# A change to a kernel

A Trainium2 kernel in raw Bass for eight cores. Each change is traced through the code before it is run; then its result is given, and at the end why.

## The inputs

From the reference program:

~~~python
D_MODEL = 1024
BATCH = 1
SEQ = 1024
DEPTH = 1
N_META = 16
BLOCK_Q = 128
HEAD_DIM = 64
N_HEADS_DIFF = 8
DIFF_V_DIM = 2 * HEAD_DIM
D_QK_DIFF = 2 * N_HEADS_DIFF * HEAD_DIM
D_DIFF = N_HEADS_DIFF * DIFF_V_DIM
N_HEADS_SB = 16
D_SB = N_HEADS_SB * HEAD_DIM
D_FF = 4 * D_MODEL
ROPE_THETA = 10000.0
EPS = 1e-6
IN_SIZES = [D_QK_DIFF, D_QK_DIFF, D_DIFF, D_SB, D_SB, D_SB, D_MODEL, D_MODEL]
D_IN = sum(IN_SIZES)
kernel_name = "hybrid_diffattn_stickbreaking_gated"
_drawn_inputs = setup_inputs
def setup_inputs(seed: int = 0) -> dict:
    key = jax.random.key(seed)
    ks = jax.random.split(key, 16)
    nrm = jax.random.normal
    f32 = jnp.float32
    return {
        "x": nrm(ks[0], (BATCH, SEQ, D_MODEL), f32),
        "meta_tokens": nrm(ks[1], (N_META, D_MODEL), f32),
        "norm_mix_g": 1.0 + 0.02 * nrm(ks[2], (DEPTH, D_MODEL), f32),
        "w_in": nrm(ks[3], (DEPTH, D_MODEL, D_IN), f32) * D_MODEL ** -0.5,
        "lambda_q1": 0.1 * nrm(ks[4], (DEPTH, HEAD_DIM), f32),
        "lambda_k1": 0.1 * nrm(ks[5], (DEPTH, HEAD_DIM), f32),
        "lambda_q2": 0.1 * nrm(ks[6], (DEPTH, HEAD_DIM), f32),
        "lambda_k2": 0.1 * nrm(ks[7], (DEPTH, HEAD_DIM), f32),
        "subln_g": 1.0 + 0.02 * nrm(ks[8], (DEPTH, DIFF_V_DIM), f32),
        "w_out_a": nrm(ks[9], (DEPTH, D_DIFF, D_MODEL), f32) * D_DIFF ** -0.5,
        "w_out_b": nrm(ks[10], (DEPTH, D_SB, D_MODEL), f32) * D_SB ** -0.5,
        "w_out": nrm(ks[11], (DEPTH, D_MODEL, D_MODEL), f32) * D_MODEL ** -0.5,
        "norm_mlp_g": 1.0 + 0.02 * nrm(ks[12], (DEPTH, D_MODEL), f32),
        "w_up": nrm(ks[13], (DEPTH, D_MODEL, D_FF), f32) * D_MODEL ** -0.5,
        "w_down": nrm(ks[14], (DEPTH, D_FF, D_MODEL), f32) * D_FF ** -0.5,
        "norm_final_g": 1.0 + 0.02 * nrm(ks[15], (D_MODEL,), f32),
    }
def setup_inputs(seed=0):
    import zlib
    import numpy as np
    out = dict(_drawn_inputs(seed))
    spreads = {}
    factors = {'norm_mix_g': 3.14,
     'lambda_k1': 4.285,
     'lambda_q2': 4.548,
     'subln_g': 18.262,
     'norm_mlp_g': 10.147,
     'norm_final_g': 22.929}
    for name, (base, spread) in spreads.items():
        noise = np.random.default_rng([zlib.crc32(name.encode()), seed]).standard_normal(out[name].shape)
        drawn = base * np.exp(spread * noise) if base else spread * noise
        out[name] = __import__('jax').numpy.asarray(drawn.astype(out[name].dtype))
    for name, factor in factors.items():
        out[name] = (out[name] * factor).astype(out[name].dtype)
    return out
~~~

## The kernel

This version passes the check below. Parts that the changes do not touch are left out, as marked.

~~~python
from contextlib import ExitStack
import itertools
import math
import numpy as np
import concourse.bass as bass
from concourse import mybir
F32 = mybir.dt.float32
F32R = mybir.dt.float32r
ALU = mybir.AluOpType
ACT = mybir.ActivationFunctionType
AXX = mybir.AxisListType.X
CORES = 8
P = 128
BANK = 512
D = 1024
KT = D // P
META = 16
LOW_AT = 32
SEQ = 1024
L = META + SEQ
ROWS = SEQ // CORES
HD = 64
UNITS = 8
D_FF = 4 * D
EPS = 1e-6
LAM_INIT = 0.8 - 0.6 * math.exp(-0.3 * 0)
SCALE = 1.0 / math.sqrt(HD)
NEG = -1.0e30
ROPE_THETA = 10000.0
K_CHUNKS = [(0, 352), (352, 344), (696, 344)]
KEY_TILES = SEQ // P + 1
TILE_GROUP = 3
GROUPS = KEY_TILES // TILE_GROUP
SLOT = KT * P
UNIT_SLOTS = 6
S_Q, S_KA, S_KB, S_V = 0, 2, 3, 4
GATE_PRODUCTS = 2 * D // BANK
GATE_SLOTS = 4
FIRST_GATE = UNITS * UNIT_SLOTS
N_SLOTS = FIRST_GATE + GATE_PRODUCTS * GATE_SLOTS
RAW, RING = 3, 4
GATE_RAW = RAW + 2
EARLY = 4
LOADS_BEHIND = {1: (0, 1), 3: (2,), 5: (3,)}
SPLITS_BEHIND = {0: (0, 1), 2: (2,), 3: (3,)}
FIRST_ORDER = (4, 5, 2, 3, 0, 1)
FIRST_PLACES = {4: 2, 5: 3}
SLOT_BEHIND = {4: 2, 5: 3, 6: 4, 7: 5, 8: 0, 9: 1}
FIRST_SLOTS = {i: n for n, i in enumerate(FIRST_ORDER)}
P_Q, P_KA, P_KB, P_V, PRODUCTS = 0, 1, 4, 7, 16
WIDE = 4 * BANK
RAW2, RING2 = 8, 4
HEADS = ("A0", "A1", "B0", "B1")
SCORE_BUF = {"A0": 0, "A1": 1, "B0": 2, "B1": 1}
REST_BUF = {"B0": 3, "B1": 4}
TURN_BUF = {"A": 0, "B0": 2, "B1": 1}
GATE_ITEMS = {
# ... lines 58 to 61 left out
LAST_VALUES = 13
PE_FIRST = {
# ... lines 64 to 67 left out
PE_SECOND = {
# ... lines 69 to 88 left out
PE_LATER = {
# ... lines 90 to 102 left out
    (15, 1): [("turn", "u", "A", 2), ("values", "u", "A", 1)],
}
def pe_table(u):
    return {0: PE_FIRST, 1: PE_SECOND}.get(u, PE_LATER)
def pe_items():
    for u in range(UNITS):
        for p in itertools.product(range(PRODUCTS), range(2)):
            for kind, whose, what, g in pe_table(u).get(p, []):
                yield u, p, kind, u if whose == "u" else u - 1, what, g
    for n, items in GATE_ITEMS.items():
        for kind, what, g in items:
            yield UNITS, (n, 1), kind, UNITS - 1, what, g
ITEMS = list(pe_items())
TURN_NO = {(w, x, g): n for n, (_, _, k, w, x, g) in enumerate([i for i in ITEMS if i[2] == "turn"])}
PROB_NO = {k: n for n, k in enumerate([k for k in TURN_NO if k[1] != "q"])}
VALUE_NO = {(w, x, g): n for n, (_, _, k, w, x, g) in enumerate([i for i in ITEMS if i[2] == "values"])}
FIRST_PRODUCTS = [P_V, P_V + 1, P_V + 2, P_KA, P_KB, P_V + 3, P_KA + 1, P_KB + 1, P_V + 4, P_KA + 2, P_KB + 2, P_V + 5, P_Q, *range(P_V + 6, PRODUCTS)]
TOKENS_FOR = {P_KA: 3, P_KB: 3, P_KA + 1: 6, P_KB + 1: 6, P_KA + 2: 8, P_KB + 2: 8, P_Q: KEY_TILES} | {P_V + t: t for t in range(KEY_TILES)}
TURN_BEHIND = {P_V: 2, P_V + 1: 3, P_V + 2: 4, P_KA: 5, P_KB: 6, P_V + 3: 7, P_KB + 1: 8, P_V + 4: 9}
ORDER = [(0, p) for p in FIRST_PRODUCTS] + [(u, p) for u in range(1, UNITS) for p in range(PRODUCTS)]
ORDER += [(UNITS, g) for g in range(GATE_PRODUCTS)]
PRODUCT_NO = {k: n for n, k in enumerate(ORDER)}
def key_col(t):
    return 0 if t == 0 else META + P * (t - 1)
def words(ap):
    return ap.bitcast(F32)
class Scratch:
    def __init__(self, nc):
        self.nc, self.ctx, self.used = nc, ExitStack(), []
    def __enter__(self):
        return self
    def __exit__(self, *a):
        if self.used and a[0] is None:
            self.nc.clear_and_free_semaphores(self.used)
            self.nc.all_engine_barrier()
        return self.ctx.__exit__(*a)
    def free_memory(self):
        self.ctx.close()
    def sb(self, name, shape, dt=F32):
        return self.ctx.enter_context(self.nc.sbuf_tensor(name, shape, dt))
    def sem(self, name):
        self.used.append(self.nc.alloc_semaphore(name))
        return self.used[-1]
    def sems(self, name, n):
        return [self.sem(f"{name}{i}") for i in range(n)]
class RowSlots:
    def __init__(self, s, first_low, first_raw, table_high, first_high, gates, raws, ob):
        def stacks(x):
            return [x[:, 2 * b:2 * b + 2, :].rearrange("p h c -> p (h c)")[:, 0:WIDE] for b in range(2)]
        self.gates = [gates[:, g, :] for g in range(2)]
        self.high = [table_high[:, :, :].rearrange("p t c -> p (t c)")[:, 0:WIDE], first_high[:, :]]
        self.low = stacks(first_low)
        self.first_raw, self.raw = stacks(first_raw), [raws[:, i, :] for i in range(RAW2 - 2)]
        self.ob = [ob[:, i, 0:D] for i in (0, 3)]
        self.first_loaded, self.raw_loaded = s.sems("f_first_loaded", 2), s.sems("f_raw_loaded", RAW2)
        self.hi_done, self.lo_done = s.sem("f_w_hi_done"), s.sem("f_w_lo_done")
        self.ob_hi_done, self.ob_lo_done = s.sem("f_ob_hi_done"), s.sem("f_ob_lo_done")
        self.x_loaded = s.sem("f_x_loaded")
    def place(self, n):
        return self.first_raw[n] if n < 2 else self.raw[(n - 2) % RAW2]
    def sem(self, n):
        return self.first_loaded[n] if n < 2 else self.raw_loaded[(n - 2) % RAW2]
    def loaded(self, n):
        return self.sem(n), 16 if n < 2 else 16 * ((n - 2) // RAW2 + 1)
def stage_attend(nc, block, s, ps, a, hn_hi, hn_lo, outs, o_ssum, o_gain, tables_at, k_all, att, x_rows, minus_half, ident, rows):
    cos, sin = tables_at[:, 0, :], tables_at[:, 1, :]
    hq_hi, hq_lo = s.sb("hq_hi", [P, KT, ROWS], F32R), s.sb("hq_lo", [P, KT, ROWS], F32R)
    w_raw = s.sb("w_raw", [P, RAW, SLOT])
    w_hi, w_lo = s.sb("w_hi", [P, RING, SLOT], F32R), s.sb("w_lo", [P, RING, SLOT], F32R)
    k_stack = [[k_all[:, 2 * b + h, :] for h in range(2)] for b in range(2)]
    rope = s.sb("rope", [P, 4, K_CHUNKS[0][1]])
    mask = s.sb("mask", [P, L + 1])
    v = s.sb("v", [P, KEY_TILES, 4, 2, HD], F32R)
    at = s.sb("at", [P, 2, 2, TILE_GROUP * P], F32R)
    q_twice = s.sb("q_twice", [P, 4, 2, HD])
    cos_q, sin_q = s.sb("cos_q", [P, HD]), s.sb("sin_q", [P, HD])
    qt_hi, qt_lo = s.sb("qt_hi", [P, 4 * P], F32R), s.sb("qt_lo", [P, 4 * P], F32R)
    o_part = s.sb("o_part", [P, 2, P])
    q_raw, q_sin = (o_part[:, i, :].rearrange("p (h c) -> p h c", h=2) for i in range(2))
    ones = s.sb("ones", [P, 1])
    mx, neg_max, z_sum = s.sb("mx", [P, 2]), s.sb("neg_max", [P, 2]), s.sb("z_sum", [P, 2])
    z_inv, z_coef = s.sb("z_inv", [P, 2]), s.sb("z_coef", [P, 1])
    n_ssum, n_rstd = s.sb("n_ssum", [P, KEY_TILES + 1]), s.sb("n_rstd", [P, KEY_TILES + 1])
    lam_in = s.sb("lam_in", [P, 4, HD])
    lam_s, neg_lam = s.sb("lam_s", [P, 8]), s.sb("neg_lam", [P, 1])
    x_loaded, g_loaded, squared = s.sems("x_loaded", KEY_TILES + 1), s.sem("g_loaded"), s.sem("squared")
    mean_eps, rooted = s.sem("mean_eps"), s.sem("rooted")
    scaled, n_turned = s.sem("scaled"), s.sem("n_turned")
    n_hi_done, n_lo_done = s.sem("n_hi_done"), s.sem("n_lo_done")
    ident_zeroed, ident_made, zeroed = s.sem("ident_zeroed"), s.sem("ident_made"), s.sem("zeroed")
    tables, q_tables, lam_loaded = s.sem("tables"), s.sem("q_tables"), s.sem("lam_loaded")
    lam_step, lam_exp = s.sem("lam_step"), s.sem("lam_exp")
    w_loaded = s.sems("w_loaded", GATE_RAW)
    w_hi_done, w_lo_done, w_used = s.sem("w_hi_done"), s.sem("w_lo_done"), s.sem("w_used")
    q_done, ka_done, kb_done, v_done = s.sem("q_done"), s.sem("ka_done"), s.sem("kb_done"), s.sem("v_done")
    q_copied, ka_copied = s.sem("q_copied"), s.sem("ka_copied")
    q_step, q_roped = s.sem("q_step"), s.sem("q_roped")
    swapped = s.sems("swapped", 2)
    sin_done, cos_done, ka_added = s.sem("sin_done"), s.sem("cos_done"), s.sem("ka_added")
    ka_hi_done, ka_lo_done = s.sem("ka_hi_done"), s.sem("ka_lo_done")
    kb_hi_done, kb_lo_done = s.sem("kb_hi_done"), s.sem("kb_lo_done")
    v_hi_done, v_lo_done = s.sem("v_hi_done"), s.sem("v_lo_done")
    meta_stacked, meta_shifted, meta_summed = s.sem("meta_stacked"), s.sem("meta_shifted"), s.sem("meta_summed")
    scored, masked, maxed, shifted = s.sem("scored"), s.sem("masked"), s.sem("maxed"), s.sem("shifted")
    exped, z_inverted, z_coefed, mixed = s.sem("exped"), s.sem("z_inverted"), s.sem("z_coefed"), s.sem("mixed")
    split_b, scanned, taken = s.sem("split_b"), s.sem("scanned"), s.sem("taken")
    turned, t_hi_done, t_lo_done = s.sem("turned"), s.sem("t_hi_done"), s.sem("t_lo_done")
    valued, o_parted, o_summed, o_squared = s.sem("valued"), s.sem("o_parted"), s.sem("o_summed"), s.sem("o_squared")
    b_folded, b_shifted, b_summed = s.sem("b_folded"), s.sem("b_shifted"), s.sem("b_summed")
    gate_done, gate_copied = s.sem("gate_done"), s.sem("gate_copied")
    S_BANKS, T_BANK, O_BANK = (4, 5, 6), 3, 7
    N_BANKS = ((6, 7), (4, 5))
# ... lines 215 to 221 left out
    def norm_place(t):
        return (0, ROWS) if t == "q" else (0, META) if t == "meta" else (META + t * P, P)
    def normed(n, low, half):
        t = norm_tiles[n]
        c0, m = norm_place(t)
        return ((hq_hi, hq_lo) if t == "q" else (hn_hi, hn_lo))[low][:, half * 4:half * 4 + 4, c0:c0 + m]
    def product_no(u, p):
        return PRODUCT_NO[u, p]
    def slot_no(u, i):
        return UNIT_SLOTS * u + (i if u else FIRST_SLOTS[i])
    def raw(n):
        at, before = (n % RAW, 0) if n < FIRST_GATE else ((n - FIRST_GATE) % GATE_RAW, FIRST_GATE)
        count = (n - before) // (GATE_RAW if before else RAW) + 1 + (before // RAW if at < RAW else 0)
        place = w_raw[:, at, :] if at < RAW else (rope[:, :, :].rearrange("p a c -> p (a c)"), mask)[at - RAW][:, 0:SLOT]
        return place, w_loaded[at], 16 * count
    def place(n):
        return FIRST_PLACES.get(n, n % RING)
    def slot_used(n):
        if n >= FIRST_GATE:
            g, i = divmod(n - FIRST_GATE, GATE_SLOTS)
            return (gate_done, g + 1) if i == GATE_SLOTS - 1 else (w_used, 2 * UNITS + (GATE_SLOTS - 1) * g + i + 1)
        u, i = divmod(n, UNIT_SLOTS)
        if u == 0:
            i = FIRST_ORDER[i]
        return {S_Q: (w_used, 2 * u + 1), S_Q + 1: (q_done, u + 1), S_KA: (ka_done, 3 * u + 3), S_KB: (kb_done, 3 * u + 3),
                S_V: (w_used, 2 * u + 2), S_V + 1: (v_done, KEY_TILES * (u + 1))}[i]
    def head_a(x):
        return ps[:, O_BANK, 0:2 * P].rearrange("p (h x c) -> p h x c", h=2, x=2)[:, :, x, :]
    def fold_place(h):
        return junk[:, (2 * h) * P:(2 * h + 1) * P], junk[0:HD, (2 * h + 1) * P:(2 * h + 2) * P]
    def value_sums(u, t):
        return meta_sum if u and t == 0 else ps[0:META if t == 0 else P, product_no(u, P_V + t) % 3, 0:2 * P]
    def hi(slot, k, n):
        return w_hi[:, place(slot), k * n:(k + 1) * n]
    def lo(slot, k, n):
        return w_lo[:, place(slot), k * n:(k + 1) * n]
    def rotate_queries(engine, u):
        s2 = sin_q[:, :].rearrange("p (x c) -> p x c", x=2)
# ... lines 260 to 269 left out
    def _(sp):
        def load_x(n):
            t = norm_tiles[n]
            src = a["x_rows"] if t == "q" else a["meta_tokens"] if t == "meta" else a["x"][t * P:(t + 1) * P, :]
            sp.dma_start(x_bufs[n][0:norm_place(t)[1], :], src).then_inc(x_loaded[n], 16)
        def load_w(n):
# ... lines 276 to 281 left out
            elif n >= RAW:
                sp.wait_ge(w_lo_done, n + 1 - (GATE_RAW if n >= FIRST_GATE + RAW else RAW))
            sp.dma_start(raw(n)[0], a["w_units"][FIRST_ORDER[n] if n < UNIT_SLOTS else n]).then_inc(raw(n)[1], 16)
        load_x(1)
# ... lines 286 to 304 left out
        def swap(u, c):
            j, n = 3 * u + c, K_CHUNKS[c][1]
            sp.wait_ge(ka_copied, j + 1)
            for q in range(4):
                o, i = 32 * q, 32 * (q ^ 1)
                sp.dma_start(rope[o:o + 32, 2 + j % 2, 0:n], rope[i:i + 32, j % 2, 0:n]).then_inc(swapped[j % 2], 16)
# ... lines 311 to 329 left out
        def load_row_slot(n):
            sp.dma_start(rows.place(n), a["w_rows"][n]).then_inc(rows.sem(n), 16)
        for n in range(FIRST_GATE + 3, N_SLOTS):
            load_w(n)
# ... lines 334 to 343 left out
    def _(pe):
# ... lines 345 to 370 left out
        def queries(u, half):
            out = ps[:, product_no(u, P_Q) % 3, 0:2 * P]
            slot = slot_no(u, S_Q) + half
            pe.wait_ge(w_lo_done, slot + 1)
            for k in range(4 * half, 4 * half + 4):
                x_hi, x_lo = hq_hi[:, k, :], hq_lo[:, k, :]
# ... lines 377 to 380 left out
        def gate_slot(n):
# ... lines 382 to 384 left out
            out, slot = ps[:, product_no(UNITS, g) % 3, :], FIRST_GATE + n
            pe.wait_ge(w_lo_done, slot + 1)
            for j in range(2):
                k = 2 * i + j
# ... lines 389 to 393 left out
        def keys(u, b, c, half):
# ... lines 395 to 397 left out
            if c == 0:
                pe.wait_ge(w_lo_done, slot + 1)
            for k in range(4 * half, 4 * half + 4):
                x_hi, x_lo = hn_hi[:, k, k0:k0 + n], hn_lo[:, k, k0:k0 + n]
# ... lines 402 to 406 left out
        def values(u, t, half):
# ... lines 408 to 410 left out
            if t == 0:
                pe.wait_ge(w_lo_done, slot + 1)
            if u == 1 and t == 0 and half == 0:
                pe.wait_ge(meta_stacked, 2)
# ... lines 415 to 523 left out
    def _(act):
        def square(n):
            m = norm_place(norm_tiles[n])[1]
            act.wait_ge(x_loaded[n], 16)
            if n:
                act.wait_ge(squared, n)
            act.activation(junk[0:m, :], x_bufs[n][0:m, :], ACT.Square, accum_out=n_ssum[0:m, n:n + 1]).then_inc(squared, 1)
        def tokens_high(n):
            m = norm_place(norm_tiles[n])[1]
            for half in range(2):
                act.wait_ge(n_turned, 2 * n + half + 1)
                act.activation(normed(n, 0, half),
                               ps[:, N_BANKS[n % 2][half], :].rearrange("p (k c) -> p k c", c=P)[:, :, 0:m],
                               ACT.Copy).then_inc(n_hi_done, 1)
        def split(n):
            if n >= N_SLOTS:
                return
            act.wait_ge(*raw(n)[1:])
            if n >= RING:
                act.wait_ge(*slot_used(SLOT_BEHIND.get(n, n - RING)))
            act.activation(w_hi[:, place(n), :], raw(n)[0], ACT.Copy).then_inc(w_hi_done, 1)
        def copy_queries(u):
            act.wait_ge(q_done, u + 1)
# ... lines 547 to 553 left out
        def open_gates(g):
            act.wait_ge(gate_done, g + 1)
            act.wait_ge(ka_added, 3 * UNITS)
            dst = rows.gates[g // 2][:, (g % 2) * BANK:(g % 2 + 1) * BANK]
            act.activation(dst, ps[:, product_no(UNITS, g) % 3, :], ACT.Sigmoid).then_inc(gate_copied, 1)
        def copy_keys(u, c):
            j, n = 3 * u + c, K_CHUNKS[c][1]
            act.wait_ge(ka_done, j + 1)
            if j >= 2:
                act.wait_ge(ka_lo_done, j - 1)
            act.activation(rope[:, j % 2, 0:n], ps[:, product_no(u, P_KA + c) % 3, 0:n], ACT.Copy).then_inc(ka_copied, 1)
        def keys_a_high(u, c):
            j, (k0, n) = 3 * u + c, K_CHUNKS[c]
            act.wait_ge(ka_added, j + 1)
            if u:
                act.wait_ge(scored, 3 * (len(HEADS) * (u - 1) + 2))
            act.activation(k_stack[0][0][0:HD, k0:k0 + n], rope[0:HD, j % 2, 0:n], ACT.Copy)
            act.activation(k_stack[0][1][HD:P, k0:k0 + n], rope[HD:P, j % 2, 0:n], ACT.Copy).then_inc(ka_hi_done, 1)
        def keys_b_high(u, c):
            j, (k0, n) = 3 * u + c, K_CHUNKS[c]
            act.wait_ge(kb_done, j + 1)
            if u:
                act.wait_ge(scored, 3 * len(HEADS) * u)
            bank = ps[:, product_no(u, P_KB + c) % 3, 0:n]
            act.activation(k_stack[1][0][0:HD, k0:k0 + n], bank[0:HD, :], ACT.Copy)
            act.activation(k_stack[1][1][HD:P, k0:k0 + n], bank[HD:P, :], ACT.Copy).then_inc(kb_hi_done, 1)
        def meta_shift(u):
            act.wait_ge(v_done, KEY_TILES * u + 1)
            if u > 1:
                act.wait_ge(meta_summed, u - 1)
            act.activation(meta_low, ps[LOW_AT:LOW_AT + META, product_no(u, P_V) % 3, 0:2 * P], ACT.Copy).then_inc(meta_shifted, 1)
# ... lines 585 to 606 left out
        def exp(u, h):
            act.wait_ge(shifted, 2 * u + h + 1)
            act.activation(att[:, h, :], att[:, h, :], ACT.Exp, bias=neg_max[:, h:h + 1],
                           accum_out=z_sum[:, h:h + 1]).then_inc(exped, 1)
        def sigmoids(u, head):
            z, rest = SCORE_BUF[head], REST_BUF[head]
            act.wait_ge(masked, 3 * (len(HEADS) * u + HEADS.index(head) + 1))
            if head == "B1" and u:
                act.wait_ge(taken, 2 * u)
            act.activation(att[:, rest, :], att[:, z, :], ACT.Sigmoid, scale=-1.0).then_inc(split_b, 1)
            act.wait_ge(split_b, 4 * u + (1 if head == "B0" else 3))
            act.activation(att[:, z, :], att[:, z, :], ACT.Sigmoid).then_inc(split_b, 1)
        def shift_b(u, h):
            whole, low = fold_place(h)
            act.wait_ge(b_folded, 2 * u + h + 1)
            if u:
                act.wait_ge(b_summed, 2 * (u - 1) + h + 1)
            act.activation(low, whole[HD:P, :], ACT.Copy).then_inc(b_shifted, 1)
        def out_part(u):
            act.wait_ge(b_folded, 2 * u + 2)
            act.wait_ge(q_roped, min(u + 2, UNITS))
            if u:
                act.wait_ge(o_summed, u)
            act.activation(o_part[:, 0, :].rearrange("p (h c) -> p h c", c=HD), head_a(1), ACT.Copy, scale=z_inv[:, 0:1]).then_inc(o_parted, 1)
# ... lines 631 to 643 left out
        def rows_high(n):
            act.wait_ge(*rows.loaded(n))
            if n == 0:
                act.wait_ge(ka_added, 3 * UNITS)
            else:
                act.wait_ge(v_done, KEY_TILES * UNITS)
            act.activation(rows.high[n], rows.place(n), ACT.Copy).then_inc(rows.hi_done, 1)
        def ob_high(g):
            act.wait_ge(b_summed, 8 * (g + 1))
            if g == 0:
                act.wait_ge(turned, TURN_NO[UNITS - 1, "A", GROUPS - 1] + 1)
            act.activation(rows.ob[0][:, g * BANK:(g + 1) * BANK], outs[:, 1, g * BANK:(g + 1) * BANK], ACT.Copy).then_inc(rows.ob_hi_done, 1)
        def out_square(u):
            act.wait_ge(o_summed, u + 1)
            act.activation(o_part[:, 0, :], outs[:, 0, u * P:(u + 1) * P], ACT.Square, accum_out=o_ssum[:, u:u + 1]).then_inc(o_squared, 1)
# ... lines 659 to 802 left out
    def _(dve):
        def scale(n):
            m = norm_place(norm_tiles[n])[1]
            dve.wait_ge(rooted, n + 1)
            dve.scalar_tensor_tensor(out=x_bufs[n][0:m, :], in0=x_bufs[n][0:m, :], scalar=n_rstd[0:m, n:n + 1],
                                     in1=gain[0:m, :], op0=ALU.mult, op1=ALU.mult).then_inc(scaled, 1)
        def tokens_low(n):
            m = norm_place(norm_tiles[n])[1]
            for half in range(2):
                dve.wait_ge(n_hi_done, 2 * n + half + 1)
                dve.tensor_tensor(normed(n, 1, half),
                                  ps[:, N_BANKS[n % 2][half], :].rearrange("p (k c) -> p k c", c=P)[:, :, 0:m],
                                  normed(n, 0, half), ALU.subtract).then_inc(n_lo_done, 1)
        def split(n):
            if n >= N_SLOTS:
                return
            dve.wait_ge(w_hi_done, n + 1)
            dve.tensor_tensor(w_lo[:, place(n), :], raw(n)[0], w_hi[:, place(n), :], ALU.subtract).then_inc(w_lo_done, 1)
        def times_cos(u, c):
            j, (k0, n) = 3 * u + c, K_CHUNKS[c]
            dve.wait_ge(swapped[j % 2], 64 * (j // 2 + 1))
            dve.tensor_tensor(rope[:, j % 2, 0:n], rope[:, j % 2, 0:n], cos[:, k0:k0 + n], ALU.mult).then_inc(cos_done, 1)
        def add_sin(u, c):
            j, n = 3 * u + c, K_CHUNKS[c][1]
            dve.wait_ge(sin_done, j + 1)
            dve.wait_ge(cos_done, j + 1)
            dve.tensor_tensor(rope[:, j % 2, 0:n], rope[:, j % 2, 0:n], rope[:, 2 + j % 2, 0:n], ALU.add).then_inc(ka_added, 1)
        def stack_low(b, src, k0, n):
            for h in range(2):
                own, other = slice(h * HD, (h + 1) * HD), slice((1 - h) * HD, (2 - h) * HD)
                stack = k_stack[b][h]
                last = dve.tensor_tensor(stack[other, k0:k0 + n], src[own, :], stack[own, k0:k0 + n], ALU.subtract)
            return last
        def keys_a_low(u, c):
            j, (k0, n) = 3 * u + c, K_CHUNKS[c]
            dve.wait_ge(ka_hi_done, j + 1)
            stack_low(0, rope[:, j % 2, 0:n], k0, n).then_inc(ka_lo_done, 1)
        def keys_b_low(u, c):
            j, (k0, n) = 3 * u + c, K_CHUNKS[c]
            dve.wait_ge(kb_hi_done, j + 1)
            stack_low(1, ps[:, product_no(u, P_KB + c) % 3, 0:n], k0, n).then_inc(kb_lo_done, 1)
        def meta_add(u):
            dve.wait_ge(meta_shifted, u)
            if u > 1:
                dve.wait_ge(v_hi_done, KEY_TILES * (u - 1) + 1)
                dve.wait_ge(v_lo_done, KEY_TILES * (u - 1) + 1)
            dve.tensor_tensor(meta_sum, ps[0:META, product_no(u, P_V) % 3, 0:2 * P], meta_low, ALU.add).then_inc(meta_summed, 1)
        def values_low(u, t):
            m = META if t == 0 else P
            dve.wait_ge(v_hi_done, KEY_TILES * u + t + 1)
            dve.tensor_tensor(v[0:m, t, :, 1, :], value_sums(u, t).rearrange("p (b c) -> p b c", c=HD),
                              v[0:m, t, :, 0, :], ALU.subtract).then_inc(v_lo_done, 1)
        def turned_low(u, what, g):
            dve.wait_ge(t_hi_done, TURN_NO[u, what, g] + 1)
            if what == "q":
                dve.tensor_tensor(qt_lo[:, :], ps[:, T_BANK, :], qt_hi[:, :], ALU.subtract).then_inc(t_lo_done, 1)
                return
            ring = PROB_NO[u, what, g] % 2
            dve.tensor_tensor(at[:, ring, 1, :], ps[:, T_BANK, 0:TILE_GROUP * P], at[:, ring, 0, :], ALU.subtract).then_inc(t_lo_done, 1)
        def add_mask(u, head):
            no, strict = len(HEADS) * u + HEADS.index(head), int(head[0] == "B")
            buf = SCORE_BUF[head]
            if u and head == "A1":
                dve.wait_ge(turned, TURN_NO[u - 1, "B1", GROUPS - 1] + 1)
            if u and head == "A0":
                dve.wait_ge(taken, 2 * u)
            if u and head == "B0":
                dve.wait_ge(turned, TURN_NO[u - 1, "B0", GROUPS - 1] + 1)
            if head == "B1":
                dve.wait_ge(mixed, u + 1)
            for c, (k0, n) in enumerate(K_CHUNKS):
                dve.wait_ge(scored, 3 * no + c + 1)
                dve.scalar_tensor_tensor(out=att[:, buf, k0:k0 + n], in0=ps[:, S_BANKS[c], 0:n], scalar=SCALE,
                                         in1=mask[:, strict + k0:strict + k0 + n], op0=ALU.mult, op1=ALU.add).then_inc(masked, 1)
        def row_max(u, h):
            dve.wait_ge(masked, 3 * (len(HEADS) * u + h + 1))
            dve.reduce_max(mx[:, h:h + 1], att[:, h, :], AXX).then_inc(maxed, 1)
            dve.wait_ge(maxed, 2 * u + h + 1)
            dve.tensor_scalar(neg_max[:, h:h + 1], mx[:, h:h + 1], -1.0, None, ALU.mult).then_inc(shifted, 1)
        def mix(u):
            dve.wait_ge(exped, 2 * u + 2)
            dve.reciprocal(z_inv[:, :], z_sum[:, :]).then_inc(z_inverted, 1)
            dve.wait_ge(z_inverted, u + 1)
            dve.tensor_scalar(z_coef[:, :], z_inv[:, 1:2], z_sum[:, 0:1], neg_lam[:, 0:1], ALU.mult, ALU.mult).then_inc(z_coefed, 1)
            dve.wait_ge(z_coefed, u + 1)
            dve.scalar_tensor_tensor(out=att[:, 0, :], in0=att[:, 1, :], scalar=z_coef[:, 0:1], in1=att[:, 0, :],
                                     op0=ALU.mult, op1=ALU.add).then_inc(mixed, 1)
        def scan(u, head):
            no = 2 * u + (0 if head == "B0" else 1)
            dve.wait_ge(split_b, 2 * no + 2)
            r = att[:, REST_BUF[head], :][:, ::-1]
            dve.tensor_tensor_scan(r, r, ones[:, 0:1].broadcast_to([P, L]), 1.0, ALU.mult, ALU.mult).then_inc(scanned, 1)
        def out_sum(u):
            dve.wait_ge(o_parted, u + 1)
            dve.scalar_tensor_tensor(out=outs[:, 0, u * P:(u + 1) * P].rearrange("p (h c) -> p h c", c=HD), in0=head_a(0), scalar=z_inv[:, 0:1],
                                     in1=o_part[:, 0, :].rearrange("p (h c) -> p h c", c=HD), op0=ALU.mult, op1=ALU.add).then_inc(o_summed, 1)
        def fold_b(u, h):
            whole, _ = fold_place(h)
            dve.wait_ge(valued, VALUE_NO[u, f"B{h}", GROUPS - 1] + 1)
            if u:
                dve.wait_ge(b_shifted, 2 * (u - 1) + h + 1)
                dve.wait_ge(b_summed, 2 * (u - 1) + h + 1)
            dve.tensor_reduce(whole, ps[:, O_BANK, 2 * P:4 * P].rearrange("p (x c) -> p c x", x=2), AXX, ALU.add).then_inc(b_folded, 1)
        def rows_low(n):
            dve.wait_ge(rows.hi_done, n + 1)
            dve.tensor_tensor(rows.low[n], rows.place(n), rows.high[n], ALU.subtract).then_inc(rows.lo_done, 1)
        def ob_low(g):
            dve.wait_ge(rows.ob_hi_done, g + 1)
            if g == 0:
                dve.wait_ge(taken, 2 * UNITS - 1)
            dve.tensor_tensor(rows.ob[1][:, g * BANK:(g + 1) * BANK], outs[:, 1, g * BANK:(g + 1) * BANK], rows.ob[0][:, g * BANK:(g + 1) * BANK],
                              ALU.subtract).then_inc(rows.ob_lo_done, 1)
        def sum_b(u, h):
            whole, low = fold_place(h)
            dve.wait_ge(b_shifted, 2 * u + h + 1)
            dve.tensor_tensor(outs[h * HD:(h + 1) * HD, 1, u * P:(u + 1) * P], whole[0:HD, :], low, ALU.add).then_inc(b_summed, 1)
        def values_phase(u):
            add_mask(u, "A1")
            row_max(u, 1)
            values_low(u, 2)
            values_low(u, 3)
            add_mask(u, "B0")
            values_low(u, 4)
            mix(u)
            values_low(u, 5)
            add_mask(u, "B1")
            scan(u, "B0")
            values_low(u, 6)
            turned_low(u, "A", 0)
            values_low(u, 7)
            if u == UNITS - 1:
                rows_low(0)
            turned_low(u, "A", 1)
            values_low(u, 8)
        dve.memset(ones[:, :], 1.0).then_inc(zeroed, 1)
        dve.memset(words(v[:, 0, :, :, :].rearrange("p h x c -> p (h x c)")), 0.0).then_inc(zeroed, 1)
        dve.memset(minus_half[:, :], -0.5).then_inc(zeroed, 1)
        dve.memset(words(meta_stack[:, :, :].rearrange("p k c -> p (k c)")), 0.0).then_inc(zeroed, 1)
        dve.wait_ge(g_loaded, 16)
        for n in range(len(norm_tiles)):
            scale(n)
            if n:
                tokens_low(n - 1)
                for slot in SPLITS_BEHIND.get(n - 1, ()):
                    split(slot)
            if 3 <= n <= 5:
                values_low(0, n - 3)
            elif n == 7:
                keys_b_low(0, 0)
                values_low(0, 3)
            elif n == 8:
                dve.wait_ge(tables, 4 * 16)
                dve.tensor_scalar(o_gain[:, :], o_gain[:, :], 1.0 - LAM_INIT, None, ALU.mult)
                dve.wait_ge(zeroed, 4)
                times_cos(0, 0)
                add_sin(0, 0)
            elif n == 9:
                keys_b_low(0, 1)
                keys_a_low(0, 0)
        tokens_low(9)
        values_low(0, 4)
        times_cos(0, 1)
        add_sin(0, 1)
        split(4)
        keys_a_low(0, 1)
        times_cos(0, 2)
        keys_b_low(0, 2)
        add_sin(0, 2)
        split(5)
        keys_a_low(0, 2)
        values_low(0, 5)
        dve.wait_ge(lam_loaded, 64)
        for n in range(2):
            dve.tensor_tensor(lam_in[:, 2 * n, :], lam_in[:, 2 * n, :], lam_in[:, 2 * n + 1, :], ALU.mult).then_inc(lam_step, 1)
            dve.wait_ge(lam_step, 2 * n + 1)
            dve.reduce_sum(lam_s[:, n:n + 1], lam_in[:, 2 * n, :], AXX).then_inc(lam_step, 1)
        dve.wait_ge(lam_exp, 1)
        dve.tensor_scalar(lam_s[:, 4:5], lam_s[:, 2:3], LAM_INIT, None, ALU.add).then_inc(lam_step, 1)
        dve.wait_ge(lam_step, 5)
        dve.tensor_tensor(neg_lam[:, :], lam_s[:, 3:4], lam_s[:, 4:5], ALU.subtract).then_inc(lam_step, 1)
        dve.wait_ge(lam_step, 6)
        dve.wait_ge(q_tables, 2 * 16)
        rotate_queries(dve, 0)
        split(slot_no(1, S_Q))
        values_low(0, 6)
        turned_low(0, "q", 0)
        split(slot_no(1, S_Q + 1))
# ... lines 990 to 1047 left out
            split(first + S_V)
            turned_low(w, "B0", 1)
            times_cos(u, 0)
            turned_low(u, "q", 0)
            add_sin(u, 0)
            split(first + S_V + 1)
            keys_a_low(u, 0)
            turned_low(w, "B0", 2)
            times_cos(u, 1)
            add_sin(u, 1)
            split(first + UNIT_SLOTS)
            turned_low(w, "B1", 0)
            fold_b(w, 0)
            keys_a_low(u, 1)
            keys_b_low(u, 0)
            times_cos(u, 2)
            add_sin(u, 2)
            sum_b(w, 0)
            turned_low(w, "B1", 1)
            keys_b_low(u, 1)
            keys_a_low(u, 2)
            keys_b_low(u, 2)
            turned_low(w, "B1", 2)
            split(first + UNIT_SLOTS + 1)
            add_mask(u, "A0")
            meta_add(u)
            row_max(u, 0)
            fold_b(w, 1)
            values_low(u, 0)
            values_low(u, 1)
            out_sum(w)
            sum_b(w, 1)
            values_phase(u)
        w, first = UNITS - 1, FIRST_GATE
        turned_low(w, "A", 2)
        split(first + 2)
        split(first + 3)
        for n in range(N_SLOTS - FIRST_GATE):
            if n == 7:
                fold_b(w, 0)
            for kind, what, group in GATE_ITEMS.get(n, []):
                if kind == "turn":
                    turned_low(w, what, group)
            if n == 0:
                scan(w, "B1")
            split(first + n + RING)
            if n == 6:
                ob_low(0)
            if n == 8:
                sum_b(w, 0)
            if n == LAST_VALUES:
                fold_b(w, 1)
                out_sum(w)
            if n == LAST_VALUES + 1:
                sum_b(w, 1)
                rows_low(1)
                ob_low(1)
    @block.gpsimd
    def _(pool):
        def rstd(n):
            m = norm_place(norm_tiles[n])[1]
            pool.wait_ge(squared, n + 1)
            pool.tensor_scalar(n_ssum[0:m, n:n + 1], n_ssum[0:m, n:n + 1], 1.0 / D, EPS, ALU.mult, ALU.add).then_inc(mean_eps, 1)
            pool.wait_ge(mean_eps, n + 1)
            pool.tensor_tensor(n_rstd[0:m, n:n + 1], n_ssum[0:m, n:n + 1], minus_half[0:m, 0:1], ALU.pow).then_inc(rooted, 1)
        def times_sin(u, c):
            j, (k0, n) = 3 * u + c, K_CHUNKS[c]
            pool.wait_ge(swapped[j % 2], 64 * (j // 2 + 1))
            pool.tensor_tensor(rope[:, 2 + j % 2, 0:n], rope[:, 2 + j % 2, 0:n], sin[:, k0:k0 + n], ALU.mult).then_inc(sin_done, 1)
        def take(u, head):
            z, rest = SCORE_BUF[head], REST_BUF[head]
            pool.wait_ge(scanned, 2 * u + (1 if head == "B0" else 2))
            pool.tensor_tensor(att[:, z, 0:L - 1], att[:, z, 0:L - 1], att[:, rest, 1:L], ALU.mult).then_inc(taken, 1)
        pool.memset(ident[:, :], 0.0).then_inc(ident_zeroed, 1)
        pool.wait_ge(ident_zeroed, 1)
        pool.affine_select(out=ident[:, :], in_=ident[:, :], pattern=[[-1, P]], compare_op=ALU.not_equal,
                           fill=1.0, base=0, channel_multiplier=1).then_inc(ident_made, 1)
        pool.wait_ge(zeroed, 3)
        for n in range(len(norm_tiles) - 1):
            rstd(n)
        pool.wait_ge(tables, 4 * 16)
        times_sin(0, 0)
        rstd(len(norm_tiles) - 1)
        times_sin(0, 1)
        times_sin(0, 2)
        pool.wait_ge(q_tables, 2 * 16)
        rotate_queries(pool, 1)
        times_sin(1, 0)
        take(0, "B0")
        times_sin(1, 1)
        take(0, "B1")
        times_sin(1, 2)
        take(1, "B0")
        for u in range(2, UNITS + 1):
            if u < UNITS:
                rotate_queries(pool, u)
            take(u - 1, "B1")
            if u < UNITS:
                for c in range(len(K_CHUNKS)):
                    times_sin(u, c)
                take(u, "B0")
    return gate_done, gate_copied, masked, o_squared, t_lo_done
def stage_finish(nc, block, s, ps, a, outs, o_ssum, o_gain, x_rows, minus_half, ident, rows, attended, out, stored):
    gate_done, gate_copied, masked, o_squared, last_lo_done = attended
    gates = rows.gates
    FC = D_FF // BANK
    def halves(x, g):
        return [("half", x, g, 0), ("half", x, g, 1)]
    def turn_of(x, g):
        return [("turn", x, g, 0)]
    steps = halves("ub", 0) + [("half", "ub", 1, 0)] + turn_of("oa", 0) + turn_of("oa", 1) + [("half", "ub", 1, 1)] + halves("ua", 0)
    steps += [("half", "ua", 1, 0)] + turn_of("m", 0) + [("half", "ua", 1, 1), ("half", "wo", 0, 0)] + turn_of("m", 1)
    steps += [("half", "wo", 1, 0), ("half", "wo", 0, 1), ("front", "wo", 1, 1)] + turn_of("hm", 0) + [("half", "wo", 1, 1)]
    steps += [("front", "up", 0, 0)] + turn_of("hm", 1) + [("half", "up", 0, 0), ("half", "up", 1, 0), ("half", "up", 0, 1), ("half", "up", 1, 1)]
    steps += [("half", "up", 2, 0)] + turn_of("r", 0) + [("half", "up", 2, 1)]
    for f in range(1, FC):
        steps += halves("up", f + 1) if 1 < f < FC - 1 else []
        steps += [("half", "dn", f - 1, 0)] + turn_of("r", f) + [("half", "dn", f - 1, 1)]
    steps += halves("dn", FC - 1)
    fronts = {t[1:] for t in steps if t[0] == "front"}
    turn_no = {t[1:3]: n for n, t in enumerate([t for t in steps if t[0] == "turn"])}
    using = [t[1:] for t in steps if t[0] == "half"]
    slot_of = {t: n for n, t in enumerate(using)}
    product_no = {t[:2]: n for n, t in enumerate([t for t in using if t[0] != "dn" and t[2] == 0])}
    N = len(using)
    ROWS_OF = {"ub": "ob", "ua": "oa", "wo": "m", "up": "hm"}
    T_BANKS, D_BANKS = (4, 5), (6, 7)
    w_hi, w_lo = s.sb("f_hi", [P, RING2 - 2, WIDE], F32R), s.sb("f_lo", [P, RING2 - 2, WIDE], F32R)
    more_raw = s.sb("f_raw", [P, 2, WIDE])
    last_gain, gain = s.sb("f_last_gain", [P, D]), s.sb("f_gain", [P, D])
    merged = s.sb("f_merged", [P, D])
    high = rows.high + [w_hi[:, i, :] for i in range(2)]
    low = rows.low + [w_lo[:, i, :] for i in range(2)]
    rows.raw.extend(more_raw[:, i, :] for i in range(2))
    o_mean, o_rstd = s.sb("f_o_mean", [P, UNITS]), s.sb("f_o_rstd", [P, UNITS])
    y = merged
    ssum, rstd = s.sb("f_ssum", [P, 2]), s.sb("f_rstd", [P, 2])
    relu, r = s.sb("f_relu", [P, 2, BANK]), s.sb("f_r", [P, 2, BANK])
    gated = r[:, 0, :]
    wide = {x: [s.sb(f"f_{x}t{i}", [P, n * P], F32R) for i in range(2)] for x, n in (("oa", KT), ("r", KT))}
    wide["ob"] = wide["m"] = rows.ob
    wide["hm"] = wide["oa"]
    w_hi_done, w_lo_done, w_used = rows.hi_done, rows.lo_done, s.sem("f_w_used")
    gain_loaded, last_gain_loaded = s.sem("f_gain_loaded"), s.sem("f_last_gain_loaded")
    o_meaned, o_inverted, o_normed = s.sem("f_o_meaned"), s.sem("f_o_inverted"), s.sem("f_o_normed")
    ob_lo_done = rows.ob_lo_done
    turned, hi_done, lo_done = s.sem("f_turned"), s.sem("f_hi_done"), s.sem("f_lo_done")
    done, emptied = s.sem("f_done"), s.sem("f_emptied")
    merged_done, added, relued = s.sem("f_merged_done"), s.sem("f_added"), s.sem("f_relued")
    squared, meaned, rooted, inverted, normed = (s.sem("f_squared"), s.sem("f_meaned"), s.sem("f_rooted"),
                                                 s.sem("f_inverted"), s.sem("f_normed"))
    source = {"oa": outs[:, 0, :], "m": merged[:, :], "hm": y[:, :]}
    slot_used, count = [], 0
    def splits_behind(at):
        if at + 1 < len(steps) and steps[at + 1][0] == "turn":
            return []
        first = at
        while steps[first][0] == "turn":
            first -= 1
        if steps[first][0] == "front":
            return []
        return [slot_of[steps[first][1:]] + RING2]
    for x, g, i in using:
        last = x != "dn" and i == 1
        count += not last
        slot_used.append((done, product_no[x, g] + 1) if last else (w_used, count))
    wo = slot_of["wo", 0, 0] + RING2
    LOW_SPLITS = {("ub", 0, 1): (), ("oa", 1, 0): (5, 6), ("ua", 0, 0): (), ("ua", 0, 1): (8,), ("m", 0, 0): (9,), ("ua", 1, 1): (10,),
                  ("m", 1, 0): (11, 12), ("wo", 1, 0): (), ("wo", 0, 1): (wo + 1,), ("wo", 1, 1): (wo + 2,), ("up", 0, 0): (wo + 3, wo + 4)}
    def high_part(n):
        return high[n % RING2]
    def low_part(n):
        return low[n % RING2]
    def split_done(n):
        return w_lo_done, n + 1
    def turned_rows(x, g, i):
        c = g % 2 * BANK
        return wide[x][i][:, c:c + BANK]
    @block.sync
    def _(sp):
        def load_w(n):
            if n >= RAW2 + 2:
                sp.wait_ge(*split_done(n - RAW2))
            sp.dma_start(rows.place(n), a["w_rows"][n]).then_inc(rows.sem(n), 16)
        sp.wait_ge(gate_done, GATE_PRODUCTS)
        for n in range(RAW2, N):
            load_w(n)
            if n == RAW2 + 1:
                sp.dma_start(gain[:, :], a["norm_mlp_g"].broadcast_to([P, D])).then_inc(gain_loaded, 16)
        sp.dma_start(last_gain[:, :], a["norm_final_g"].broadcast_to([P, D])).then_inc(last_gain_loaded, 16)
        for half in range(2):
            c = slice(half * BANK, (half + 1) * BANK)
            sp.wait_ge(normed, half + 3)
            sp.dma_start(out[:, c], y[:, c]).then_inc(stored, 16)
        sp.wait_ge(stored, 32)
    @block.tensor
    def _(pe):
        def turn(x, g):
            no = turn_no[x, g]
            if no >= 2:
                pe.wait_ge(lo_done, no - 1)
            else:
                pe.wait_ge(masked, 3 * len(HEADS) * UNITS)
            if x == "oa":
                pe.wait_ge(o_normed, 1)
            elif x == "m":
                pe.wait_ge(merged_done, g + 1)
            elif x == "hm":
                pe.wait_ge(normed, g + 1)
            elif x == "r":
                pe.wait_ge(emptied, product_no["up", g] + 1)
            src = r[:, g % 2, :] if x == "r" else source[x][:, g * BANK:(g + 1) * BANK]
            for i in range(4):
                mm = pe.transpose(ps[:, T_BANKS[no % 2], i * P:(i + 1) * P], src[:, i * P:(i + 1) * P], ident[:, :])
            mm.then_inc(turned, 1)
        def half(x, g, i, tiles4):
            slot = slot_of[x, g, i]
            x_high, x_low = high_part(slot), low_part(slot)
            if x == "dn":
                bank, rows, tiles = ps[:, D_BANKS[i], :], "r", g
                first, last = g == 0, g == FC - 1
            else:
                bank, rows, tiles = ps[:, product_no[x, g] % 4, :], ROWS_OF[x], i
                first, last = i == 0, i == 1
                if first and product_no[x, g] >= 4:
                    pe.wait_ge(emptied, product_no[x, g] - 3)
                elif first and product_no[x, g] == 3:
                    pe.wait_ge(last_lo_done, len(TURN_NO))
                elif first:
                    pe.wait_ge(gate_copied, 2 + product_no[x, g])
            if x == "ub" and g == 0:
                pe.wait_ge(ob_lo_done, tiles + 1)
            elif g == 0 or x == "dn" or rows == "hm":
                pe.wait_ge(lo_done, turn_no[rows, tiles] + 1)
            if slot == slot_of["dn", 0, 0]:
                pe.wait_ge(squared, 1)
            pe.wait_ge(*split_done(slot))
            x_hi, x_lo = turned_rows(rows, tiles, 0), turned_rows(rows, tiles, 1)
            for k in tiles4:
                kc, wc = slice(k * P, (k + 1) * P), slice(k * BANK, (k + 1) * BANK)
                pe.matmul(bank, x_hi[:, kc], x_low[:, wc], start=(first and k == 0), stop=False)
                pe.matmul(bank, x_lo[:, kc], x_high[:, wc], start=False, stop=False)
                mm = pe.matmul(bank, x_hi[:, kc], x_high[:, wc], start=False, stop=(last and k == 3))
            if tiles4[-1] == 3:
                mm.then_inc(slot_used[slot][0], 1)
        for kind, x, g, i in steps:
            if kind == "turn":
                turn(x, g)
            elif kind == "front":
                half(x, g, i, (0, 1))
            else:
                half(x, g, i, (2, 3) if (x, g, i) in fronts else (0, 1, 2, 3))
    @block.scalar
    def _(act):
        def split(n):
            if n >= N:
                return
            act.wait_ge(*rows.loaded(n))
            if n >= RING2:
                act.wait_ge(*slot_used[n - RING2])
            else:
                act.wait_ge(gate_done, GATE_PRODUCTS)
            act.activation(high_part(n), rows.place(n), ACT.Copy).then_inc(w_hi_done, 1)
        def high(x, g):
            no, dst = turn_no[x, g], turned_rows(x, g, 0)
            act.wait_ge(turned, no + 1)
            if x == "m":
                act.wait_ge(done, product_no["ub", 1] + 1)
            if x == "hm":
                act.wait_ge(done, product_no["ua", 1] + 1)
            if x == "r" and g >= 2:
                act.wait_ge(*slot_used[slot_of["dn", g - 2, 1]])
            if x == "oa":
                act.activation(dst, ps[:, T_BANKS[no % 2], :], ACT.Copy, scale=o_gain[:, 0:1]).then_inc(hi_done, 1)
            else:
                act.activation(dst, ps[:, T_BANKS[no % 2], :], ACT.Copy).then_inc(hi_done, 1)
        def row_norm(n):
            act.wait_ge(added, 2 * n + 2)
            junk = ps[:, 6 - 6 * n:8 - 6 * n, :].rearrange("p b c -> p (b c)")
            if n:
                act.wait_ge(emptied, len(product_no))
            act.activation(junk, x_rows[:, :], ACT.Square, accum_out=ssum[:, n:n + 1]).then_inc(squared, 1)
        def rectify(f):
            no = product_no["up", f]
            act.wait_ge(done, no + 1)
            if f >= 2:
                act.wait_ge(emptied, no - 1)
            if f == 0:
                act.wait_ge(inverted, 1)
            act.activation(relu[:, f % 2, :], ps[:, no % 4, :], ACT.Relu, scale=rstd[:, 0:1]).then_inc(relued, 1)
        for n in range(2, RING2):
            split(n)
        for at, (kind, x, g, i) in enumerate(steps):
            if kind == "front":
                continue
            if kind == "turn":
                high(x, g)
                if x == "hm" and g == 1:
                    row_norm(0)
            elif x == "up" and i == 1:
                rectify(g)
            for n in splits_behind(at):
                split(n)
        row_norm(1)
    @block.vector
    def _(dve):
        def split(n):
            if n >= N:
                return
            dve.wait_ge(w_hi_done, n + 1)
            dve.tensor_tensor(low_part(n), rows.place(n), high_part(n), ALU.subtract).then_inc(w_lo_done, 1)
        def low(x, g):
            no, dst, hi = turn_no[x, g], turned_rows(x, g, 1), turned_rows(x, g, 0)
            dve.wait_ge(hi_done, no + 1)
            if x == "oa":
                dve.scalar_tensor_tensor(out=dst, in0=ps[:, T_BANKS[no % 2], :], scalar=o_gain[:, 0:1], in1=hi,
                                         op0=ALU.mult, op1=ALU.subtract).then_inc(lo_done, 1)
            else:
                dve.tensor_tensor(dst, ps[:, T_BANKS[no % 2], :], hi, ALU.subtract).then_inc(lo_done, 1)
        def empty(x, g):
            no = product_no[x, g]
# ... lines 1369 to 1394 left out
        def row_mean(n):
            dve.wait_ge(squared, n + 1)
            dve.tensor_scalar(ssum[:, n:n + 1], ssum[:, n:n + 1], 1.0 / D, EPS, ALU.mult, ALU.add).then_inc(meaned, 1)
        def row_inverse(n, of):
            dve.reciprocal(rstd[:, n:n + 1], of[:, n:n + 1]).then_inc(inverted, 1)
        def row_scale(n, row_gain, c):
            dve.scalar_tensor_tensor(out=y[:, c], in0=x_rows[:, c], scalar=rstd[:, n:n + 1], in1=row_gain[:, c],
                                     op0=ALU.mult, op1=ALU.mult).then_inc(normed, 1)
# ... lines 1403 to 1407 left out
        for at, (kind, x, g, i) in enumerate(steps):
            if kind == "front":
                continue
            if kind == "turn":
                low(x, g)
                if x == "hm" and g == 1:
                    row_mean(0)
# ... lines 1415 to 1430 left out
    @block.gpsimd
    def _(pool):
        pool.wait_ge(o_squared, UNITS)
        pool.tensor_scalar(o_mean[:, :], o_ssum[:, :], 1.0 / P, EPS, ALU.mult, ALU.add).then_inc(o_meaned, 1)
        pool.wait_ge(o_meaned, 1)
        pool.tensor_tensor(o_rstd[:, :], o_mean[:, :], minus_half[:, :], ALU.pow).then_inc(o_inverted, 1)
        pool.wait_ge(meaned, 2)
        pool.tensor_tensor(rstd[:, 1:2], ssum[:, 1:2], minus_half[:, 0:1], ALU.pow).then_inc(rooted, 1)
def build(nc, a, out):
    with ExitStack() as keep, Scratch(nc) as s:
        def kept(name, shape, dt=F32):
            return keep.enter_context(nc.sbuf_tensor(name, shape, dt))
        ps = keep.enter_context(nc.psum_tensor("banks", [P, 8, BANK], F32))
# ... lines 1444 to 1446 left out
        with ExitStack() as first:
            tables = first.enter_context(nc.sbuf_tensor("tables", [P, 2, L], F32))
        table_high = kept("table_high", [P, 2, L], F32R)
        with ExitStack() as first:
            first_raw = first.enter_context(nc.sbuf_tensor("first_raw", [P, 4, L], F32))
        k_all = kept("k_stack", [P, 4, L], F32R)
        with ExitStack() as first:
            att = first.enter_context(nc.sbuf_tensor("att", [P, 5, L], F32))
        ob = kept("ob", [P, 5, L], F32R)
        with ExitStack() as first:
            hn_hi, hn_lo = (first.enter_context(nc.sbuf_tensor(x, [P, KT, L], F32R)) for x in ("hn_hi", "hn_lo"))
        gates, first_high, raws = kept("gates", [P, 2, D]), kept("first_high", [P, WIDE], F32R), kept("raws", [P, RAW2 - 2, WIDE])
        kept("hn_rest", [P, 2 * KT * L - RAW2 * WIDE])
        rows = RowSlots(s, k_all, first_raw, table_high, first_high, gates, raws, ob)
# ... lines 1461 to 1464 left out
def rope_tables():
    inv = (np.float32(ROPE_THETA) ** (-np.arange(0, HD, 2, dtype=np.float32) / np.float32(HD))).astype(np.float32)
    ang = inv[:, None] * np.arange(L, dtype=np.float32)[None, :]
    cos, sin = np.cos(ang).astype(np.float32), np.sin(ang).astype(np.float32)
    return np.concatenate([cos] * 4, axis=0), np.concatenate([-sin, sin, -sin, sin], axis=0)
# ... lines 1470 to 1484 left out
    def wide(w, k0, c0):
        return w[k0 * P:(k0 + 4) * P, c0:c0 + BANK].reshape(4, P, BANK).transpose(1, 0, 2).reshape(P, WIDE)
    def product(w, c):
        return [wide(w, k0, c * BANK) for k0 in (0, 4)]
# ... lines 1489 to 1495 left out
def kernel(**inputs):
# ... lines 1497 to 1520 left out
    aps = {k[3:]: nc.dram_tensor(k, y.shape, F32, kind="ExternalInput").ap() for k, y in maps[0].items()}
    out = nc.dram_tensor("out_rows", (ROWS, D), F32, kind="ExternalOutput").ap()
# ... lines 1523 to 1526 left out
~~~

## The check

Each version is built for the chip and then run in the instruction-level simulator with its race detector on. The run must end, and the outputs must be finite and agree with the reference within bounds. A version can fail by a data race, a semaphore race, a deadlock, NaN or inf, wrong values, a read of memory that it has not written, or a refusal by the build. The simulator fills memory that was never written with NaN and refuses most reads of bytes that still belong to an earlier tile.

## Change 1, to the kernel above

~~~diff
--- before.py
+++ after.py
@@ -903,9 +903,6 @@
                 dve.wait_ge(b_shifted, 2 * (u - 1) + h + 1)
                 dve.wait_ge(b_summed, 2 * (u - 1) + h + 1)
             dve.tensor_reduce(whole, ps[:, O_BANK, 2 * P:4 * P].rearrange("p (x c) -> p c x", x=2), AXX, ALU.add).then_inc(b_folded, 1)
-        def rows_low(n):
-            dve.wait_ge(rows.hi_done, n + 1)
-            dve.tensor_tensor(rows.low[n], rows.place(n), rows.high[n], ALU.subtract).then_inc(rows.lo_done, 1)
         def ob_low(g):
             dve.wait_ge(rows.ob_hi_done, g + 1)
             if g == 0:
@@ -930,8 +927,6 @@
             values_low(u, 6)
             turned_low(u, "A", 0)
             values_low(u, 7)
-            if u == UNITS - 1:
-                rows_low(0)
             turned_low(u, "A", 1)
             values_low(u, 8)
         dve.memset(ones[:, :], 1.0).then_inc(zeroed, 1)
@@ -1100,7 +1095,6 @@
                 out_sum(w)
             if n == LAST_VALUES + 1:
                 sum_b(w, 1)
-                rows_low(1)
                 ob_low(1)
     @block.gpsimd
     def _(pool):
@@ -1118,6 +1112,9 @@
             z, rest = SCORE_BUF[head], REST_BUF[head]
             pool.wait_ge(scanned, 2 * u + (1 if head == "B0" else 2))
             pool.tensor_tensor(att[:, z, 0:L - 1], att[:, z, 0:L - 1], att[:, rest, 1:L], ALU.mult).then_inc(taken, 1)
+        def rows_low(n):
+            pool.wait_ge(rows.hi_done, n + 1)
+            pool.tensor_tensor(rows.low[n], rows.place(n), rows.high[n], ALU.subtract).then_inc(rows.lo_done, 1)
         pool.memset(ident[:, :], 0.0).then_inc(ident_zeroed, 1)
         pool.wait_ge(ident_zeroed, 1)
         pool.affine_select(out=ident[:, :], in_=ident[:, :], pattern=[[-1, P]], compare_op=ALU.not_equal,
@@ -1146,6 +1143,9 @@
                 for c in range(len(K_CHUNKS)):
                     times_sin(u, c)
                 take(u, "B0")
+            if u == UNITS - 1:
+                rows_low(0)
+        rows_low(1)
     return gate_done, gate_copied, masked, o_squared, t_lo_done
 def stage_finish(nc, block, s, ps, a, outs, o_ssum, o_gain, x_rows, minus_half, ident, rows, attended, out, stored):
     gate_done, gate_copied, masked, o_squared, last_lo_done = attended
~~~

### Trace

1. The hunks in order.
 - Hunk 1 deletes DVE's `rows_low(n)`: a wait on `rows.hi_done`, then a subtract into `rows.low[n]` with an increment of `rows.lo_done`.
 - Hunk 2 deletes `rows_low(0)` from `values_phase(7)`.
 - Hunk 3 deletes `rows_low(1)` from DVE's gate loop at n = 14.
 - Hunk 4 defines the same function on `pool`.
 - Hunk 5 calls `rows_low(0)` at Pool's u = 7, and `rows_low(1)` after Pool's loop.

2. Are the operands legal on Pool? `rows.low[n]` is a view of `k_all`, `rows.place(n)` of `first_raw`, and `rows.high[n]` is `table_high` or `first_high`. All come from `sbuf_tensor`. The Trainium skill's GPSIMD reference bars Pool only from PSUM and gives elementwise tensor_tensor as supported but slower: about 4.5 µs against 2.3 µs for 2048 fp32. The width here is `WIDE` = 2048 on 128 partitions. The types F32 and F32R are those that DVE used. Nothing printed refuses the operands.

3. Does Pool overwrite keys that are still being read? `k_all` holds the score operands. Pool reaches `rows_low(0)` after `take(7, "B0")`, which waits `scanned` >= 15. The fifteenth increment is `scan(7, "B0")`, issued on DVE after `add_mask(7, "B1")`, which waited `scored` up to 3*31+3 = 96. All score products therefore precede it. `rows_low(1)` follows `take(7, "B1")`, waiting `scanned` >= 16. Both key overwrites are ordered.

4. Are the inputs ready? `rows_high(n)` waits for its load and increments `rows.hi_done`. ACT alone increments that semaphore, first here and then in the finish stage's `split`. Values 1 and 2 can only mean slots 0 and 1. The Pool waits are exact.

5. Is there a cycle? Pool blocks on `hi_done` >= 1 before `take(7, "B1")`. ACT's call site of `rows_high` is left out. In the version before the change, DVE waited for the same value before `scan(7, "B1")`, which `take(7, "B1")` needs, so `rows_high(0)` could not depend on that take. The same reasoning covers `rows_high(1)`: the old wait came before `ob_low(1)`, and Pool's remaining work is behind `o_squared`, from `out_square`, which needs nothing of `rows_low(1)`. No cycle appears.

6. Who increments `rows.lo_done` now? The finish stage sets `w_hi_done, w_lo_done, w_used = rows.hi_done, rows.lo_done, ...`. Its DVE `split(n)` does `dve.wait_ge(w_hi_done, n + 1)` and then `.then_inc(w_lo_done, 1)`. Slots 0 and 1 are now counted by Pool and slots 2 onward by DVE. Formerly all came from one in-order queue. Is Pool's second increment ordered before DVE's first?

7. `split(2)` on DVE waits `hi_done` >= 3. ACT reaches 3 by `split(2)`, whose printed waits are `rows.loaded(2)` and `gate_done` >= 4. Neither names Pool's `rows_low(1)`. `ob_low(1)`, ahead of it on DVE, waits `ob_hi_done` only. Pool's last order to the other engines before `rows_low(1)` is `taken` = 16, so it covers `rows_low(0)`'s place but not `rows_low(1)`. The call of DVE's first splits falls in lines left out. The finish stage's opening waits on `gate_done` on SP and ACT show no barrier doing that work, and the printed data waits supply no edge.

8. What does a consumer see? PE's `half("ub", 0, 1)` uses slot 1 and does `pe.wait_ge(*split_done(slot))`, that is `lo_done` >= 2. It also waits `ob_lo_done` >= 2, which DVE's `ob_low(1)` supplies without Pool's `rows_low(1)`. Count on one schedule: Pool slot 0 gives 1, DVE slot 2 gives 2, and Pool slot 1 is still running. The wait passes and PE reads `low[1]` before its subtraction has finished. In the other order the same value 2 comes from Pool. Two different increments can meet one wait.

9. Is the overlap narrow enough to be excluded? Both chains start from `rows_high(1)`. Pool needs about 4.5 µs; ACT's 2048-element copy, near 1.9 µs, plus DVE's subtract, near 2.3 µs, take about as long when nothing else intervenes. Timing cannot order them. SP's `load_w(10)`, waiting `lo_done` >= 3, has the same mixed sources.

10. Weighing: operand legality, key reuse and progress close. The count on `rows.lo_done` does not: unordered increments from Pool and DVE can both satisfy PE's wait for slot 1. This ambiguity belongs to the dependency structure, so a race detector should report it whichever engine finishes first. An actual early read of `low[1]` would be its consequence on some schedules. The forecast is a semaphore race.

Verdict before the run: it fails with a semaphore race (chance of passing: 7 in 100).

### Result

The version failed with a semaphore race.

~~~text
SemaphoreRace: DVE (I-8619) increments semaphore 112:f_w_lo_done from 2 to 3 and is not ordered after PE (I-7726)'s wait for it >= 2, which can be met by Pool (I-7626) (incremented it to 2) and also by this update: on hardware the wait may pass after either.
~~~

## Trying a fix

Step 8 found this fault: PE (I-7726) waits `f_w_lo_done` >= 2, Pool (I-7626) supplies 2, and DVE (I-8619), the finish stage's `split(2)`, adds 3 unordered. DVE must wait for Pool's two increments before its first. No other semaphore changed producer.

~~~diff
--- before.py
+++ after.py
@@ -1356,4 +1356,6 @@
                 return
             dve.wait_ge(w_hi_done, n + 1)
+            if n == 2:
+                dve.wait_ge(w_lo_done, 2)
             dve.tensor_tensor(low_part(n), rows.place(n), high_part(n), ALU.subtract).then_inc(w_lo_done, 1)
         def low(x, g):
~~~

Before DVE's first increment only Pool's two can satisfy the new wait. DVE's update to 3 then follows both increments that PE's wait counts, and later DVE updates follow in order. Pool needs `scanned` >= 16, which DVE supplied before this stage, and `hi_done` >= 2, so no cycle appears. The left-out first splits likely start with slot 2. A data race on the shared bytes of `k_all` and `first_raw`, hidden by the first report, is the remaining risk, and a small one. Chance of passing: 90 in 100.

The patched version passed the check.

The run confirms that the added wait removes the report and leaves no other fault that the check finds; the patched version was not run on a chip. The patch cures the fault: DVE's increments now follow both of Pool's. It gives up the overlap of DVE's `split(2)` with Pool's `rows_low(1)`. "DVE must wait" is too strong: a separate semaphore for Pool's two increments, returned by `split_done` for n < 2, with the counts it returns for n >= 2 lowered by two, would also do. That the splits start with slot 2 was guessed at left-out lines.

## Why change 1 failed

An increment that a wait did not count is safe when it is ordered after that wait or after the increments that the wait counted. The detector's message applies this rule, and here DVE's update had neither order. Before the change DVE's in-order queue gave the second. Had DVE's update come before Pool's second, PE could have read `low[1]` unfinished: harm inferred from the printed dependencies, not run.

The trace in hindsight. Steps 6 to 8 decided it: mixed sources on `rows.lo_done`, no printed edge, and the count 1, 2 with slot 1 unfinished. These steps hold.

Recounted: 3*31+3 = 96, `scanned` 15 and 16, `gate_done` 4, `ob_lo_done` 2 and `load_w(10)` at 3 all agree with the code. Step 9's copy is 186 + 0.833*2048, near 1.9 µs.

Step 5 rests on left-out `rows_high` call sites, and step 7 on left-out DVE split calls. The message names DVE's increment against PE's wait; by the rule above, the report also means that this increment is not ordered after Pool's second, which was step 7's question. The patched version's pass supports, in simulation only, steps 2, 3 and 5, since it keeps the Pool subtracts and their places.

To carry over. When some producers of a counted semaphore are moved to another engine, list every engine still incrementing it, and for each wait check that every increment it does not count is ordered after the wait or after the increments that it counts. Being in one in-order queue may have been the only thing that fixed the count.
